# A change to a kernel

A Trainium2 kernel in raw Bass. Each change is traced through the code before it is run; then its result is given, and at the end why.

## The inputs

From the reference program:

~~~python
D_MODEL = 1024
BATCH = 1
SEQ = 1024
DEPTH = 1
CHUNK = 64
WINDOW = 128
WIN_CHUNKS = WINDOW // CHUNK
KEY_BLOCK = WIN_CHUNKS * CHUNK
HEAD_DIM = 64
ATTN_WIDTH = D_MODEL // 2
N_Q_HEADS = ATTN_WIDTH // HEAD_DIM
N_KV_HEADS = 2
Q_PER_KV = N_Q_HEADS // N_KV_HEADS
KV_WIDTH = N_KV_HEADS * HEAD_DIM
POOL_WIDTH = D_MODEL - ATTN_WIDTH
POOL_WINDOWS = (2, 4, 8, 16)
N_POOL_GROUPS = len(POOL_WINDOWS)
POOL_GROUP_DIM = POOL_WIDTH // N_POOL_GROUPS
IN_WIDTH = ATTN_WIDTH + 2 * KV_WIDTH + POOL_WIDTH
MIX_WIDTH = ATTN_WIDTH + POOL_WIDTH
D_FF = -(-8 * D_MODEL // (3 * 256)) * 256
N_BUCKETS = 32
MAX_DISTANCE = 128
EPS = 1e-6
NEG_INF = -1e30
N_MOD = 6
kernel_name = "hybrid_swa_sink_pool_block"
_drawn_inputs = setup_inputs
def setup_inputs(seed: int = 0) -> dict:
    key = jax.random.key(seed)
    ks = jax.random.split(key, 20)
    f32 = jnp.float32
    nrm = lambda k, shape, s: jax.random.normal(k, shape, f32) * s
    return {
        "x": nrm(ks[0], (BATCH, SEQ, D_MODEL), 1.0),
        "c": nrm(ks[1], (BATCH, D_MODEL), 1.0),
        "w_ada": nrm(ks[2], (DEPTH, D_MODEL, N_MOD * D_MODEL), 0.5 * D_MODEL ** -0.5),
        "b_ada": nrm(ks[3], (DEPTH, N_MOD * D_MODEL), 0.1),
        "norm1_gain": 1.0 + nrm(ks[4], (DEPTH, D_MODEL), 0.05),
        "w_in": nrm(ks[5], (DEPTH, D_MODEL, IN_WIDTH), D_MODEL ** -0.5),
        "q_gain": 1.0 + nrm(ks[6], (DEPTH, HEAD_DIM), 0.05),
        "k_gain": 1.0 + nrm(ks[7], (DEPTH, HEAD_DIM), 0.05),
        "attn_sinks": nrm(ks[8], (DEPTH, N_Q_HEADS), 0.5),
        "rel_bias_table": nrm(ks[9], (N_BUCKETS, N_Q_HEADS), 0.5),
        "w_pool": nrm(ks[10], (DEPTH, N_POOL_GROUPS, POOL_GROUP_DIM, POOL_GROUP_DIM), POOL_GROUP_DIM ** -0.5),
        "pool_scale": 1.0 + nrm(ks[11], (DEPTH, POOL_WIDTH), 0.1),
        "attn_out_gain": 1.0 + nrm(ks[12], (DEPTH, ATTN_WIDTH), 0.05),
        "pool_out_gain": 1.0 + nrm(ks[13], (DEPTH, POOL_WIDTH), 0.05),
        "w_out": nrm(ks[14], (DEPTH, MIX_WIDTH, D_MODEL), MIX_WIDTH ** -0.5),
        "norm2_gain": 1.0 + nrm(ks[15], (DEPTH, D_MODEL), 0.05),
        "w_gate": nrm(ks[16], (DEPTH, D_MODEL, D_FF), D_MODEL ** -0.5),
        "w_up": nrm(ks[17], (DEPTH, D_MODEL, D_FF), D_MODEL ** -0.5),
        "w_down": nrm(ks[18], (DEPTH, D_FF, D_MODEL), D_FF ** -0.5),
    }
def setup_inputs(seed=0):
    import zlib
    import numpy as np
    out = dict(_drawn_inputs(seed))
    spreads = {}
    factors = {'norm1_gain': 4.099,
     'q_gain': 8.0,
     'k_gain': 8.0,
     'attn_sinks': 8.0,
     'attn_out_gain': 5.202,
     'pool_out_gain': 5.202,
     'norm2_gain': 4.005}
    for name, (base, spread) in spreads.items():
        noise = np.random.default_rng([zlib.crc32(name.encode()), seed]).standard_normal(out[name].shape)
        drawn = base * np.exp(spread * noise) if base else spread * noise
        out[name] = __import__('jax').numpy.asarray(drawn.astype(out[name].dtype))
    for name, factor in factors.items():
        out[name] = (out[name] * factor).astype(out[name].dtype)
    return out
~~~

## The kernel

This version passes the check below. Parts that the changes do not touch are left out, as marked.

~~~python
import math
from contextlib import ExitStack
import numpy as np
import concourse.bass as bass
from concourse import mybir
ALU = mybir.AluOpType
ACT = mybir.ActivationFunctionType
AX = mybir.AxisListType
F32 = mybir.dt.float32
F32R = mybir.dt.float32r
P = 128
EPS = 1e-6
NEG = -1e30
CHUNK = 64
HD = 64
NQ = 8
NKV = 2
# ... lines 18 to 35 left out
def build_program(nc, x, c, w_ada, b_ada, norm1_gain, w_in, q_gain, k_gain, attn_sinks, rel_bias_table,
                  w_pool, pool_scale, attn_out_gain, pool_out_gain, w_out, norm2_gain, w_gate, w_up,
                  w_down, identity, onehot, inv_count, xt, w_adat, out):
    SEQ, D = x.shape[1], x.shape[2]
    NT = SEQ // P
    KT = D // P
    QW = NQ * HD
    KVW = 2 * NKV * HD
    PW = D - QW
    IN = QW + KVW + PW
    NP = len(WINDOWS)
    NPR = NQ // 2
# ... lines 48 to 50 left out
    HALF = 512
    NH = D // HALF
    RING = 4
# ... lines 54 to 57 left out
    rel_dram = nc.dram_tensor("rel_scratch", (NQ, CHUNK, 3 * CHUNK), F32, kind="Internal").ap()
    mixed_dram = nc.dram_tensor("mixed_scratch", (NT, P, KT * P), F32, kind="Internal").ap()
    bs_dram = nc.dram_tensor("bs_scratch", (4, P, KT // 2, 2, 512), F32, kind="Internal").ap()
    with ExitStack() as ctx:
        def sb(name, shape, dt=F32, at=None):
            return (at or ctx).enter_context(nc.sbuf_tensor(name, shape, dt))
        def sem(name):
            return ctx.enter_context(nc.semaphore(name))
        ident = sb("ident", [P, P])
        ones = sb("ones", [P, P])
        vcol = sb("vcol", [P, 96])
        mod_col = sb("mod_col", [P, 2, KT])
        mod_sum = sb("mod_sum", [P, 4, KT])
        b1 = sb("b1", [P, KT])
        g1bc = sb("g1bc", [P, D])
        g2bc = sb("g2bc", [P, D])
        cact = sb("cact", [P, 3, KT])
        a1 = sb("a1", [P, KT])
# ... lines 76 to 87 left out
        def place(name, shape, offset, dt=F32):
            return nc.alloc_sbuf_tensor_at(name, shape, dt, offset=offset)
        home = {}
# ... lines 91 to 97 left out
        KB = 1024
        BASE = nc.sbuf_base
# ... lines 100 to 103 left out
        wi_hi = place("wi_hi", [P, KT, IN], BASE, F32R)
        wi_raw = place("wi_raw", [P, KT, IN], BASE + 40 * KB)
        wi_lo = place("wi_lo", [P, KT, IN], BASE + 40 * KB, F32R)
# ... lines 107 to 113 left out
        (qkv, p_sb, sq_qk, ss_qk, ms_qk, rs_qk, qn, kn, kT, bias, pext, win_a, win_b, mix_p, wpl, qbd, v_nat,
         v_mix, s_sb, pt_sb, nmax, nmax0, sinkin, sinkex, rowsum, den, rden, sinks, nsinks, mT, sq_m, sq_s,
         acc, crow, bp) = row_of(
# ... lines 117 to 119 left out
            ("bias", [P, 3, NPR, P]), ("pext", [P, 2, NP, HALO + P]), ("win_a", [P, NP, HALO + P]),
            ("win_b", [P, NP, HALO + P]), ("mix_p", [P, NP, P]), ("wpl", [P, NP, P]),
            ("qbd", [P, NPR, 2, 2, CHUNK]), ("v_nat", [P, 2, NKV, 2, HD]), ("v_mix", [P, 3, NKV, 2, HD]),
            ("s_sb", [P, 2, NPR, P]), ("pt_sb", [P, 2, NPR, P]), ("nmax", [P, 2, NPR]),
            ("nmax0", [P, 2, NPR]), ("sinkin", [P, 2, NPR]), ("sinkex", [P, 2, NPR]),
# ... lines 125 to 132 stand in the diff
        rel_sb = pt_sb[0:NQ, 0].rearrange("p a b -> p (a b)")[:, 0:3 * CHUNK]
        invc = pt_sb[:, 0]
# ... lines 135 to 180 left out
        ps = ctx.enter_context(nc.psum_tensor("ps", [P, 8, HALF], F32))
        def bank(b):
            return ps[:, b, :]
        def bank4(b):
            return ps[:, b, :].rearrange("p (a b) -> p a b", a=4)
        C0, N1, BA = 0, KT, 2 * KT
        N2 = BA + 6 * KT
        AO, PO = N2 + KT, N2 + KT + NPR
        QG = PO + NP
        KG = QG + 1
        NV = KG + 1
# ... lines 192 to 200 stand in the diff
        TILES = HALF0 + HALF1
        PARTNER = dict(zip(HALF1, HALF0))
# ... lines 203 to 206 left out
        STREAMED = (T3, T4, B22, T2)
# ... lines 208 to 231 left out
        const_in = sem("const_in")
        c_in = sem("c_in")
        gate_in = sem("gate_in")
# ... lines 235 to 239 left out
        xt2_in = sem("xt2_in")
        stage_in = [sem(f"stage_in{b}") for b in range(RING)]
# ... lines 242 to 252 stand in the diff
        wi_hi_done = sem("wi_hi_done")
# ... lines 254 to 261 left out
        red_done = sem("red_done")
# ... lines 263 to 269 stand in the diff
        pool_chain = sem("pool_chain")
# ... lines 271 to 273 left out
        hhi_done = sem("hhi_done")
# ... lines 275 to 281 stand in the diff
        v_done = sem("v_done")
# ... lines 283 to 295 left out
        ssm_ps = sem("ssm_ps")
        ssm_done = sem("ssm_done")
# ... lines 298 to 327 left out
            return x1_tile(t)[:, n * HALF:(n + 1) * HALF]
# ... lines 329 to 335 stand in the diff
            return stage[:, n % RING, :]
        def first_view(j):
            return ada_in_raw[:, j, :]
# ... lines 339 to 376 left out
        def t_dest(t, w, low):
            if (t, w) in STG_ORDER:
                return stg[STG_ORDER.index((t, w)) % 2][:, low]
            cols = slice(HALF1.index(t) * P, (HALF1.index(t) + 1) * P)
# ... lines 381 to 388 left out
        def _(sp):
            sp.dma_start(vrow[0:KT, :], c[0].rearrange("(r p) -> r p", p=P)).then_inc(c_in, 16)
            sp.dma_start(ident[:, :], identity).then_inc(c_in, 16)
# ... lines 392 to 428 stand in the diff
                    for j in range(KT // 2):
# ... lines 430 to 438 left out
            def load_stream(p, n, first=False):
                src = bs_dram[(STREAMED.index(T2), STREAMED.index(T3), STREAMED.index(T4), STREAMED.index(B22))[n]]
# ... lines 441 to 548 left out
            for n, (t, h) in enumerate(LAST_ADDS):
# ... lines 550 to 552 left out
                cols = slice(h * HALF, (h + 1) * HALF)
# ... lines 554 to 556 left out
        def _(act):
# ... lines 558 to 561 left out
            for v, row, n in ((norm2_gain[0], N2, KT), (attn_out_gain[0], AO, NPR), (pool_out_gain[0], PO, NP)):
                act.dma_start(vrow[row:row + n, :], v.rearrange("(r p) -> r p", p=P)).then_inc(vrow2_in, 16)
# ... lines 564 to 568 left out
            act.activation(vcol[:, 0:N2], bank(7)[:, 0:N2], ACT.Copy).then_inc(vcol_done, 1)
            def small_vectors():
                act.wait_ge(small_ps, 4)
                act.activation(vcol[:, N2:QG], bank(7)[:, N2:QG], ACT.Copy)
                act.activation(vcol[:, KG:NV], bank(7)[:, KG:NV], ACT.Copy)
                act.activation(gmix[:, :], bank(7)[:, AO:AO + KT], ACT.Copy)
# ... lines 575 to 589 stand in the diff
                with nc.allow_non_contiguous_dma(reason="eight sinks"):
                    for h in range(2):
                        act.dma_start(sinks[h * HD:(h + 1) * HD, :],
                                      attn_sinks[0].rearrange("(r h) -> h r", h=2)[h].partition_broadcast(HD)
                                      ).then_inc(const_in, 16)
            def square_x(t):
                act.wait_ge(x_in, 16 * (t + 1))
                act.activation(x_st[:, :], x_st[:, :], ACT.Square, accum_out=ssx[:, t:t + 1]).then_inc(ssx_done, 1)
                if t + 1 < NT:
                    act.wait_ge(ssx_done, t + 1)
                    act.dma_start(x_st[:, :], x_d[(t + 1) * P:(t + 2) * P, :]).then_inc(x_in, 16)
# ... lines 601 to 603 left out
            def h_high(t):
# ... lines 605 to 610 stand in the diff
                act.wait_ge(a1_done, j + 1)
# ... lines 612 to 649 stand in the diff
                act.wait_ge(pt_done, 2 * t + ch + 1)
                if t >= 1:
                    act.wait_ge(pv_done, 2 * (t - 1) + ch + 1)
                act.activation(pt_sb[:, ch], bank4(5 + ch), ACT.Copy).then_inc(pt_evac, 1)
# ... lines 654 to 663 left out
            def exps(a, ch):
                act.wait_ge(nmax_done, 2 * a + ch + 1)
                for r in range(NPR):
                    act.activation(s_sb[:, ch, r, :], s_sb[:, ch, r, :], ACT.Exp,
                                   bias=nmax[:, ch, r:r + 1], accum_out=rowsum[:, ch, r:r + 1])
                act.activation(sinkex[:, ch, :], sinkin[:, ch, :], ACT.Exp).then_inc(exp_done, 1)
            def evac_k(a):
                act.wait_ge(kT_done, a + 1)
                kps = bank(6)[:, 0:2 * P].rearrange("p (k c q) -> p k c q", k=NKV, c=2)
                for ch in range(2):
                    last = act.activation(kT[:, :, a % 2 + 2 * ch, :], kps[:, :, ch, :], ACT.Copy,
                                          scale=vcol[:, KG:KG + 1])
                last.then_inc(kT_evac, 1)
            def evac_ssm(t):
                act.wait_ge(ssm_ps, t + 1)
                act.activation(ssm[:, t, :], bank(4)[:, KVW:KVW + 2], ACT.Copy).then_inc(ssm_done, 1)
            def split_m(t):
                act.wait_ge(piece_in[t], 32)
                act.activation(h_hi[:, :, tok(t)], m_raw[:, :, tok(t)], ACT.Copy).then_inc(mhi_done, 1)
            def wo_high(k):
                act.wait_ge(wo_scaled, k + 1)
                act.activation(wo_hi_row(k), wo_raw[:, k, :], ACT.Copy).then_inc(wo_hi_done, 1)
# ... lines 686 to 691 stand in the diff
                if 0 <= z:
# ... lines 693 to 696 left out
                    act.activation(mT[:, NPR:KT, :], bank4(7), ACT.Copy).then_inc(y_evac, 1)
# ... lines 698 to 732 left out
                if 0 <= z:
# ... lines 734 to 740 left out
                        act.wait_ge(sqs_done, z)
# ... lines 742 to 766 stand in the diff
                    wo_high(1)
# ... lines 768 to 786 left out
            def copy_u(p, o, m, first=False):
# ... lines 788 to 790 left out
                dst = (u2s if o == S2 else u3s)[m]
# ... lines 792 to 883 left out
            for t in range(NT - 1):
# ... lines 885 to 894 left out
                if t - 1 in HALF1:
                    t_high(t - 1, T3)
                    t_high(t - 1, T4)
# ... lines 898 to 904 stand in the diff
                    a_high(0, A12, 0, 0, first=True)
# ... lines 906 to 1038 left out
        def _(pool):
            chain = [0]
            def link(ins):
                chain[0] += 1
                ins.then_inc(pool_chain, 1)
                pool.wait_ge(pool_chain, chain[0])
# ... lines 1045 to 1061 left out
            for it in range(NT + 2):
                a, z = it - 1, it - 2
                if 0 <= a < NT:
# ... lines 1065 to 1074 left out
                    pool.tensor_tensor(win_b[:, 3:, HALO:E], win_a[:, 3:, HALO:E], win_a[:, 3:, HALO - 8:E - 8],
                                       ALU.add).then_inc(win_done, 1)
                if it < NT:
                    pool.wait_ge(ssqk_done, it + 1)
# ... lines 1079 to 1085 stand in the diff
                if 1 <= z:
                    rms_mix(z - 1)
# ... lines 1088 to 1091 left out
            def add_p5(p, g, j):
                pool.wait_ge(v_copied, 4 * p + 2 * g + j + 1)
                for t in (HALF0[2 * g + j], HALF1[2 * g + j]):
                    pool.tensor_tensor(x1_half(t, 1), x1_half(t, 1), p1s[j][:, :], ALU.add).then_inc(pool_evac, 1)
# ... lines 1096 to 1122 left out
        def _(dve):
            chain = [0]
            def link(ins):
                chain[0] += 1
                ins.then_inc(dve_chain, 1)
                dve.wait_ge(dve_chain, chain[0])
# ... lines 1129 to 1133 left out
            def column_sum(piece, row, v, j):
                return dve.scalar_tensor_tensor(out=piece, in0=piece, scalar=1.0, in1=row, op0=ALU.mult, op1=ALU.mult,
                                                accum_out=mod_sum[:, v, j:j + 1])
            def fold(n):
                mm, k = pieces[n]
                piece_landed(dve, n)
                if mm != GATE1:
                    ins = column_sum(piece_view(n), crow[:, :], {SCALE2: 2, SHIFT2: 3}[mm], k)
                elif k == 0:
                    ins = dve.tensor_scalar(acc[:, :], piece_view(n), cact[:, 0, 0:1], None, ALU.mult)
                else:
                    dve.wait_ge(ada_used, n)
                    ins = dve.scalar_tensor_tensor(out=acc[:, :], in0=piece_view(n), scalar=cact[:, 0, k:k + 1],
                                                   in1=acc[:, :], op0=ALU.mult, op1=ALU.add)
                ins.then_inc(ada_used, 1)
            def scale_column(j):
                dve.wait_ge(ada_in[j], 16)
                if j == 0:
                    dve.wait_ge(small_ps, 3)
# ... lines 1153 to 1161 stand in the diff
            def fold_gate2(k):
                dve.wait_ge(stage_in[k % 3], 16 * (len(pieces) // RING + k // 3 + 1))
                if k == 0:
                    dve.tensor_scalar(g2_acc[:, :], g2_stage[:, 0, :], cact[:, 0, 0:1], None, ALU.mult).then_inc(g2_used, 1)
                    return
                dve.wait_ge(g2_used, k)
                dve.scalar_tensor_tensor(out=g2_acc[:, :], in0=g2_stage[:, k % 3, :], scalar=cact[:, 0, k:k + 1],
# ... lines 1169 to 1175 stand in the diff
                                             ALU.add)
                last.then_inc(g2_done, 1)
            def take(mm, banks):
                if mm == GATE1:
                    dve.wait_ge(red_done, 1)
                    dve.wait_ge(gate_in, 32)
# ... lines 1182 to 1194 left out
            def probs(a, ch):
                dve.wait_ge(exp_done, 2 * a + ch + 1)
                link(dve.tensor_tensor(den[:, ch, :], rowsum[:, ch, :], sinkex[:, ch, :], ALU.add))
                link(dve.reciprocal(rden[:, ch, :], den[:, ch, :]))
# ... lines 1199 to 1207 stand in the diff
                dve.memset(bias[:, 2, :, CHUNK:P], NEG).then_inc(bias_done, 1)
                dve.wait_ge(shift_done, 3)
                link(dve.memset(win_b[:, :, 0:1], 0.0))
            def scale_wo(it):
                for k in SCALED[it]:
                    dve.wait_ge(wo_in[k // 4], 16 * 4)
                    dve.scalar_tensor_tensor(out=wo_raw[:, k, :], in0=wo_raw[:, k, :], scalar=gmix[:, k:k + 1],
                                             in1=g1bc[:, :], op0=ALU.mult, op1=ALU.mult).then_inc(wo_scaled, 1)
            def wo_low(k):
                dve.wait_ge(wo_hi_done, k + 1)
                dve.tensor_tensor(wo_lo[:, k, :], wo_raw[:, k, :], wo_hi_row(k).bitcast(F32),
                                  ALU.subtract).then_inc(wo_lo_done, 1)
# ... lines 1220 to 1223 left out
            def mixed_sum(t, part):
# ... lines 1225 to 1234 left out
                dve.scalar_tensor_tensor(out=x1_tile(t), in0=ps[:, b:b + 2, :].rearrange("p a b -> p (a b)"),
                                         scalar=rsm[:, t, part:part + 1], in1=x1_tile(t), op0=ALU.mult,
# ... lines 1237 to 1242 stand in the diff
                dve.wait_ge(hhi_done, KT + t)
                dve.wait_ge(p_chain, t - 1)
                dve.tensor_tensor(ht_lo[:, t % 2], xs_of(t), ht_hi[:, t % 2].bitcast(F32), ALU.subtract
                                  ).then_inc(hlo_done, 1)
            def h_low_block(j, t0, t1):
                dve.wait_ge(hhi_done, blocks_ready(j, t1 - 1))
                dve.scalar_tensor_tensor(out=ht_lo[:, t0:t1, j, :], in0=xs[:, t0:t1, j, :], scalar=a1[:, j:j + 1],
                                         in1=ht_hi[:, t0:t1, j, :].bitcast(F32), op0=ALU.mult, op1=ALU.subtract
# ... lines 1251 to 1259 stand in the diff
                dve.wait_ge(shift_done, 1)
                if t >= 1:
                    dve.wait_ge(qkn_done, t)
                dve.scalar_tensor_tensor(out=qkv[:, 0:QW], in0=q_bank(t), scalar=rsx[:, t:t + 1], in1=bqkv[:, 0:QW],
                                         op0=ALU.mult, op1=ALU.add).then_inc(q_evac, 1)
            def evac_kv(t):
                dve.wait_ge(kv_chain, max(t + 1, 2))
                dve.wait_ge(shift_done, 2)
                if t >= 1:
                    dve.wait_ge(v_done, t)
                    dve.wait_ge(qkn_done, t)
                dve.scalar_tensor_tensor(out=qkv[:, QW:], in0=kv_bank(t), scalar=rsx[:, t:t + 1], in1=bqkv[:, QW:],
                                         op0=ALU.mult, op1=ALU.add).then_inc(kv_evac, 1)
            def evac_p(t):
# ... lines 1274 to 1277 left out
                dve.scalar_tensor_tensor(out=p_sb[:, :], in0=p_bank(t), scalar=rsx[:, t:t + 1], in1=bp[:, :],
                                         op0=ALU.mult, op1=ALU.add).then_inc(p_evac, 1)
            def wi_low(j, cols=slice(0, IN), part=1):
                dve.wait_ge(wi_hi_done, j + part + 1)
# ... lines 1282 to 1304 stand in the diff
            for it in range(NT + 2):
                a, z = it - 1, it - 2
                if it == NT:
                    m_low(0)
                    wo_low(2)
                    wo_low(3)
                if it == NT + 1:
                    wo_low(6)
# ... lines 1313 to 1320 stand in the diff
                    evac_kv(it)
                if 0 <= a < NT:
                    for ch in range(2):
# ... lines 1324 to 1331 left out
                        dve.tensor_tensor(sinkin[:, ch, :], sinks[:, :], nmax[:, ch, :], ALU.add).then_inc(nmax_done, 1)
                        if ch == 0 and prepared(it):
                            h_low(prepared(it))
                if it == NT - 1:
# ... lines 1336 to 1343 stand in the diff
                        dve.wait_ge(set_pool, 2)
                    v = qkv[:, QW + NKV * HD:].rearrange("p (k d) -> p k d", k=NKV)
                    for dst, h in ((v_mix[0:CHUNK, it % 3], slice(0, CHUNK)), (v_mix[CHUNK:P, (it + 1) % 3], slice(CHUNK, P)),
                                   (v_nat[:, it % 2], slice(0, P))):
# ... lines 1348 to 1360 stand in the diff
                    dve.wait_ge(win_done, a + 1)
# ... lines 1362 to 1380 left out
                if it < NT:
                    dve.wait_ge(rsqk_done, it + 1)
                    if it >= 1:
                        dve.wait_ge(kT_done, it)
# ... lines 1385 to 1401 stand in the diff
                        gain_columns(a2, 0, N2)
                if 0 <= z:
# ... lines 1404 to 1408 left out
                    dve.tensor_tensor(sq_s[:, :, :], s[:, :, 0, :], s[:, :, 1, :], ALU.add).then_inc(sqs_done, 1)
                if 1 <= it < NT - 1:
                    evac_q(it + 1)
                if it < NT:
                    for n in range(sum(FOLDS[:it]) if it else 3, sum(FOLDS[:it + 1])):
# ... lines 1414 to 1422 stand in the diff
            def h2_rows(t):
# ... lines 1424 to 1431 left out
            def h2_low(t):
                dve.wait_ge(h2hi_done, HALF0.index(t) + 1)
                dve.tensor_tensor(h_lo[:, :, tok(t)], xn2[XBUF[t]][:, :].rearrange("p (k t) -> p k t", k=KT),
                                  h_hi[:, :, tok(t)].bitcast(F32), ALU.subtract).then_inc(h2_done, 1)
# ... lines 1436 to 1475 left out
            def gate(dst, silu, up, p, number):
# ... lines 1477 to 1481 left out
            def act_sum(d, p):
                a21, a22, a11, a12 = u2s[1][:, :], u3s[1][:, :], silu_sb, p1s[1][:, :]
                if d == D_S1:
                    dve.wait_ge(gated_done, 4 * p + 4)
                    ins = dve.tensor_tensor(D_RAW[D_S1], a21, a22, ALU.add)
                elif d == D_S3:
                    ins = dve.tensor_tensor(D_RAW[D_S3], a11, a21, ALU.subtract)
                elif d == D_S2:
                    dve.wait_ge(d_sum, 4 * p + 1)
                    ins = dve.tensor_tensor(D_RAW[D_S2], D_RAW[D_S1], a11, ALU.subtract)
                else:
                    dve.wait_ge(d_sum, 4 * p + 3)
                    dve.wait_ge(actlo_done, 7 * p + 2)
                    ins = dve.tensor_tensor(D_RAW[D_S4], a12, D_RAW[D_S2], ALU.subtract)
# ... lines 1496 to 1783 left out
        def _(pe):
            def mm3(dst, s_hi, s_lo, m_hi, m_lo, start, stop, onto=False):
                pe.matmul(dst, s_hi, m_hi, start=start, stop=False, skip_group_check=onto)
                pe.matmul(dst, s_hi, m_lo, start=False, stop=False, skip_group_check=onto)
                return pe.matmul(dst, s_lo, m_hi, start=False, stop=stop, skip_group_check=onto)
            def sum_gate1(banks):
                pe.wait_ge(ada_used, KT)
                for n, b in enumerate(banks):
                    last = pe.matmul(bank(b), ones[:, :], acc[:, n * HALF:(n + 1) * HALF], start=True, stop=True)
                last.then_inc(red_done, 1)
            pe.wait_ge(c_in, 32)
            pe.transpose(bank(3)[:, 0:KT], vrow[0:KT, :], ident[0:KT, 0:KT]).then_inc(small_ps, 1)
# ... lines 1796 to 1801 stand in the diff
            for k in range(KT):
                last = pe.transpose(bank4(k // 4)[:, k % 4, :], cact[:, 0, k:k + 1].broadcast_to([P, P]), ident[:, :])
# ... lines 1804 to 1815 left out
            def project_block(t, j, parts=(0, 1, 2)):
                pe.wait_ge(hlo_done, blocks_ready(j, t))
                if j == 0 and t == 1:
                    pe.wait_ge(crow_done, 1)
                chains = ((q_bank(t), Q_COLS, q_chain), (kv_bank(t), KV_COLS, kv_chain), (p_bank(t), P_COLS, p_chain))
                for n in parts:
                    dst, cols, done = chains[n]
                    pe.wait_ge(wi_lo_done, j + 2 if j or n else 1)
                    shared = t == 1 and n == 1
                    last = mm3(dst, ht_hi[:, t, j, :], ht_lo[:, t, j, :], wi_hi[:, j, cols], wi_lo[:, j, cols],
                               j == 0 and not shared, j == KT - 1, n == 1)
                    if j == KT - 1:
                        last.then_inc(done, 1)
            def shift_part(part, js):
# ... lines 1830 to 1858 stand in the diff
                    last = mm3(dst, ht_hi[:, b, k, :], ht_lo[:, b, k, :], wi_hi[:, k, cols], wi_lo[:, k, cols],
# ... lines 1860 to 1905 left out
            for it in range(NT + 2):
# ... lines 1907 to 1944 left out
                if 0 <= z and it != NT:
# ... lines 1946 to 1952 stand in the diff
                    if a >= 1:
                        pe.wait_ge(pt_evac, 2 * a)
                    for g in range(NKV):
                        last = pe.transpose(bank(6)[:, g * P:(g + 1) * P], kn[:, g].rearrange("p a d -> p (a d)"),
# ... lines 1957 to 1980 left out
                if it == NT - 1:
                    pe.wait_ge(kv_evac, it)
# ... lines 1983 to 1988 left out
                    out_chain(1, 0)
# ... lines 1990 to 1996 stand in the diff
            def transpose_x2(t):
# ... lines 1998 to 2005 left out
            for t in range(1, NT):
# ... lines 2007 to 2018 left out
                if t == NT - 3:
# ... lines 2020 to 2026 stand in the diff
                for k in range(KT // 2):
                    last = mm3(bank(dst[m]), r[:, 0, k, :], r[:, 1, k, :], h_hi[:, k0 + k, tokens], h_lo[:, k0 + k, tokens],
# ... lines 2029 to 2226 left out
~~~

## The check

Each version is built for the chip and then run in the instruction-level simulator with its race detector on. The run must end, and the outputs must be finite and agree with the reference within bounds. A version can fail by a data race, a semaphore race, a deadlock, NaN or inf, wrong values, a read of memory that it has not written, or a refusal by the build. The simulator fills memory that was never written with NaN and refuses most reads of bytes that still belong to an earlier tile.

## Change 1, to the kernel above

~~~diff
--- before.py
+++ after.py
@@ -125,8 +125,9 @@
             ("rowsum", [P, 2, NPR]), ("den", [P, 2, NPR]), ("rden", [P, 2, NPR]), ("sinks", [P, NPR]),
             ("nsinks", [P, NPR]), ("mT", [P, KT, P]), ("sq_m", [P, KT, P]), ("sq_s", [P, 2, P]),
             ("acc", [P, D]), ("crow", [P, D]), ("bp", [P, PW]))
-        sh_hi = place("sh_hi", [P, KT, P], home["s_sb"], F32R)
-        sh_lo = place("sh_lo", [P, KT, P], home["win_a"], F32R)
+        sh = place("sh", [P, KT, 2], home["s_sb"], F32R)
+        shrow_q = place("shrow_q", [2, QW], home["win_a"])
+        shrow_kp = place("shrow_kp", [2, KVW + PW], home["s_sb"] + 64)
         vrow = mT[:, 0, :]
         onehot_sb = sq_m[0:BUCKETS, 0:2, :].rearrange("p a b -> p (a b)")[:, 0:3 * CHUNK]
         table_sb = sq_m[0:BUCKETS, 2, 0:NQ]
@@ -192,9 +193,9 @@
         SCALE1, SHIFT1, GATE1, SHIFT2, SCALE2, GATE2 = 1, 0, 2, 3, 4, 5
         BG = (GATE1, SCALE2, SHIFT2)
         pieces = [(mm, k) for mm in BG for k in range(KT)]
-        FOLDS = (5, 3, 4, 4, 4, 4, 0, 0)
+        FOLDS = (3, 4, 4, 5, 5, 3, 0, 0)
         SCALED = ((), (), (), (), (), (0, 1), (2, 3, 4), (5,), (6, 7))
-        TAKEN = {2: GATE1, 4: SCALE2, 6: SHIFT2}
+        TAKEN = {3: GATE1, 5: SCALE2, 6: SHIFT2}
         assert sum(FOLDS) == len(BG) * KT
         HALF0 = (0, 1, 3, 5)
         HALF1 = (2, 4, 6, 7)
@@ -242,11 +243,11 @@
         ada_in = [sem(f"ada_in{k}") for k in range(KT)]
         cact_done = sem("cact_done")
         crow_done = sem("crow_done")
-        a1_done, shift_sum = sem("a1_done"), sem("shift_sum")
+        scale_sum, a1_done, shift_sum = sem("scale_sum"), sem("a1_done"), sem("shift_sum")
+        b1_done = sem("b1_done")
         ada_used = sem("ada_used")
         g2_used = sem("g2_used")
         g2_acc_done = sem("g2_acc_done")
-        g2_red_done = sem("g2_red_done")
         g2_done = sem("g2_done")
         shhi_done, shlo_done, shift_ps, shift_done = sem("shhi_done"), sem("shlo_done"), sem("shift_ps"), sem("shift_done")
         piece_in = [sem(f"piece_in{k}") for k in range(KT)]
@@ -263,7 +264,7 @@
         mod_done = sem("mod_done")
         rel_done = sem("rel_done")
         rel_out = sem("rel_out")
-        bias_in = sem("bias_in")
+        shrow_done = sem("shrow_done")
         bias_done = sem("bias_done")
         wpl_done = sem("wpl_done")
         dve_chain = sem("dve_chain")
@@ -275,7 +276,6 @@
         hlo_done = sem("hlo_done")
         q_chain, kv_chain, p_chain = sem("q_chain"), sem("kv_chain"), sem("p_chain")
         q_evac, kv_evac, p_evac = sem("q_evac"), sem("kv_evac"), sem("p_evac")
-        sqqk_done = sem("sqqk_done")
         ssqk_done = sem("ssqk_done")
         rsqk_done = sem("rsqk_done")
         qkn_done = sem("qkn_done")
@@ -329,7 +329,7 @@
         def wo_hi_row(k):
             return wo_hi[k // 4][:, k % 4, :]
         def prepared(it):
-            return it + 1 if 3 <= it < NT - 1 else None
+            return it + 1 if 2 <= it < NT - 1 else None
         def out_banks(t, part):
             return 0 if part == 0 and t >= 1 else 2
         def piece_view(n):
@@ -392,37 +392,47 @@
             def load_scale(j):
                 sp.dma_start(first_view(j), wat_d[SCALE1 * D + j * P:SCALE1 * D + (j + 1) * P, :]).then_inc(ada_in[j], 16)
             def load_shift(j):
-                sp.wait_ge(a1_done, j + 1)
+                sp.wait_ge(scale_sum, j + 1)
                 sp.dma_start(first_view(j), wat_d[SHIFT1 * D + j * P:SHIFT1 * D + (j + 1) * P, :]).then_inc(ada_in[j], 16)
             def load_wi(j):
                 sp.dma_start(wi_raw[:, j, :], win_d[j * P:(j + 1) * P, :]).then_inc(piece_in[j], 16)
             def load_xt(t):
                 sp.dma_start(xs_of(t), xt[t]).then_inc(xt2_in if t == 2 else xt_in[t % 2], 16)
             load_scale(0)
+            load_wi(0)
             load_xt(0)
-            load_wi(0)
             load_xt(1)
             sp.dma_start(onehot_sb, onehot).then_inc(table_in, 16)
             sp.dma_start(table_sb, rel_bias_table).then_inc(table_in, 16)
             for j in range(1, KT):
                 load_scale(j)
                 load_wi(j)
-                if j >= 2:
-                    load_shift(j - 2)
+                if j >= 3:
+                    load_shift(j - 3)
+                if j == 4:
+                    sp.wait_ge(rel_done, 1)
+                    sp.dma_start(rel_dram, rel_sb.unsqueeze(1).broadcast_to([NQ, CHUNK, 3 * CHUNK])).then_inc(rel_out, 16)
                 if j == 5:
                     sp.dma_start(x_st[:, :], x_d[0:P, :]).then_inc(x_in, 16)
-            load_shift(KT - 2)
-            load_shift(KT - 1)
-            sp.wait_ge(rel_done, 1)
+            for j in range(KT - 3, KT):
+                load_shift(j)
             load_xt(2)
-            sp.dma_start(g1bc[:, :], b_ada[0, GATE1 * D:(GATE1 + 1) * D].partition_broadcast(P)).then_inc(gate_in, 16)
-            sp.dma_start(g2bc[:, :], b_ada[0, GATE2 * D:(GATE2 + 1) * D].partition_broadcast(P)).then_inc(gate_in, 16)
+            sp.wait_ge(rel_out, 16)
+            for h in range(2):
+                sp.dma_start(bias[h * CHUNK:(h + 1) * CHUNK, 0],
+                             bass.AP(rel_dram.tensor, h * CHUNK * 3 * CHUNK + CHUNK - 1,
+                                     [[3 * CHUNK - 1, CHUNK], [2 * CHUNK * 3 * CHUNK, NPR], [1, P]])).then_inc(const_in, 16)
+            sp.dma_start(invc[:, :, :], inv_count.partition_broadcast(P)).then_inc(const_in, 16)
             sp.wait_ge(hlo_done, KT + 1)
             load_xt(3)
-            sp.wait_ge(shift_sum, KT)
             for n, (mm, k) in enumerate(pieces):
-                if n >= RING:
+                if n < RING:
+                    sp.wait_ge(shift_sum, KT - RING + n + 1)
+                else:
                     sp.wait_ge(ada_used, n - RING + 1)
+                if n == RING:
+                    for bc, gate in ((g1bc, GATE1), (g2bc, GATE2)):
+                        sp.dma_start(bc[:, :], b_ada[0, gate * D:(gate + 1) * D].partition_broadcast(P)).then_inc(gate_in, 16)
                 src = wa_d[k * P:(k + 1) * P, mm * D:(mm + 1) * D] if mm == GATE1 else wat_d[mm * D + k * P:mm * D + (k + 1) * P, :]
                 sp.dma_start(piece_view(n), src).then_inc(stage_in[n % RING], 16)
                 if (mm, k) == (GATE1, KT - 1):
@@ -575,15 +585,7 @@
                 act.activation(vcol[:, QG:QG + 1], bank(7)[:, QG:QG + 1], ACT.Copy, scale=HD ** -0.5).then_inc(vcol_done, 1)
                 act.wait_ge(small_ps, 5)
                 act.activation(rel_sb, bank(6)[0:NQ, 0:3 * CHUNK], ACT.Copy).then_inc(rel_done, 1)
-                act.wait_ge(rel_done, 1)
-                act.dma_start(rel_dram, rel_sb.unsqueeze(1).broadcast_to([NQ, CHUNK, 3 * CHUNK])).then_inc(rel_out, 16)
             def constants():
-                act.wait_ge(rel_out, 16)
-                for h in range(2):
-                    act.dma_start(bias[h * CHUNK:(h + 1) * CHUNK, 0],
-                                  bass.AP(rel_dram.tensor, h * CHUNK * 3 * CHUNK + CHUNK - 1,
-                                          [[3 * CHUNK - 1, CHUNK], [2 * CHUNK * 3 * CHUNK, NPR], [1, P]])).then_inc(bias_in, 16)
-                act.dma_start(invc[:, :, :], inv_count.partition_broadcast(P)).then_inc(const_in, 16)
                 act.dma_start(wpl[:, :, :], w_pool[0].rearrange("g c d -> c g d")).then_inc(const_in, 16)
                 act.dma_start(psc_bc, pool_scale[0].rearrange("(g d) -> g d", g=NP).partition_broadcast(P)
                               ).then_inc(const_in, 16)
@@ -605,6 +607,12 @@
                 act.wait_ge(xs_done, t - 1)
                 act.wait_ge(p_chain, t - 1)
                 act.activation(ht_hi[:, t % 2], xs_of(t), ACT.Copy).then_inc(hhi_done, 1)
+            def gain_column(j):
+                if j == 0:
+                    act.wait_ge(b1_done, 1)
+                act.wait_ge(scale_sum, j + 1)
+                act.activation(a1[:, j:j + 1], mod_sum[:, 0, j:j + 1], ACT.Identity, scale=vcol[:, N1 + j:N1 + j + 1],
+                               bias=b1[:, j:j + 1]).then_inc(a1_done, 1)
             def h_high_block(j, t0, t1):
                 if j == 0:
                     xt_landed(act, t0)
@@ -612,38 +620,49 @@
                 act.activation(ht_hi[:, t0:t1, j, :], xs[:, t0:t1, j, :], ACT.Copy, scale=a1[:, j:j + 1]).then_inc(hhi_done, 1)
             def shift_high(j):
                 act.wait_ge(shift_sum, j + 1)
-                act.activation(sh_hi[:, j, :], mod_sum[:, 1, j:j + 1].broadcast_to([P, P]), ACT.Identity,
+                act.activation(sh[:, j, 0:1], mod_sum[:, 1, j:j + 1], ACT.Identity,
                                bias=vcol[:, BA + SHIFT1 * KT + j:BA + SHIFT1 * KT + j + 1]).then_inc(shhi_done, 1)
             def square_qk(t):
                 act.wait_ge(q_evac, t + 1)
                 act.wait_ge(kv_evac, t + 1)
                 if t >= 1:
-                    act.wait_ge(ssqk_done, t)
-                act.activation(sq_qk[:, :, :].rearrange("p h d -> p (h d)"), qkv[:, 0:QW + NKV * HD], ACT.Square
-                               ).then_inc(sqqk_done, 1)
+                    act.wait_ge(rsqk_done, t)
+                for h in range(NQ + NKV):
+                    last = act.activation(sq_qk[:, h, :], qkv[:, h * HD:(h + 1) * HD], ACT.Square, accum_out=ss_qk[:, h:h + 1])
+                last.then_inc(ssqk_done, 1)
+            def shift_row(part):
+                act.wait_ge(shift_ps, part + 1)
+                dst, src = ((shrow_q[:, :], bank(5)[0:2, :]), (shrow_kp[:, 0:KVW], bank(6)[0:2, 0:KVW]),
+                            (shrow_kp[:, KVW:], bank(7)[0:2, :]))[part]
+                act.activation(dst, src, ACT.Copy).then_inc(shrow_done, 1)
             def keep_shift(part):
-                act.wait_ge(shift_ps, part + 1)
+                act.wait_ge(shift_ps, part + 4)
                 dst, src = ((bqkv[:, 0:QW], bank(5)), (bqkv[:, QW:], bank(6)[:, 0:KVW]), (bp[:, :], bank(7)))[part]
                 act.activation(dst, src, ACT.Copy).then_inc(shift_done, 1)
             def wi_high(j, cols=slice(0, IN)):
                 act.wait_ge(piece_in[j], 16)
                 act.activation(wi_hi[:, j, cols], wi_raw[:, j, cols], ACT.Copy).then_inc(wi_hi_done, 1)
+            gain_column(0)
             wi_high(0, slice(0, QW))
             h_high_block(0, 0, 1)
-            act.activation(crow[:, :], ps[:, 0:2, :].rearrange("p a b -> p (a b)"), ACT.Copy).then_inc(crow_done, 1)
             wi_high(0, slice(QW, IN))
             h_high_block(0, 1, 2)
-            for j in range(1, KT):
+            act.activation(crow[:, :], ps[:, 0:2, :].rearrange("p a b -> p (a b)"), ACT.Copy).then_inc(crow_done, 1)
+            wi_high(1)
+            gain_column(1)
+            h_high_block(1, 0, 2)
+            for j in range(2, KT):
+                gain_column(j)
                 h_high_block(j, 0, 2)
                 wi_high(j)
                 if j == 2:
                     small_vectors()
-                if j == 4:
+                if j >= 4:
+                    shift_high(j - 4)
+                if j == 5:
                     constants()
-                if j >= 3:
-                    shift_high(j - 3)
             square_x(0)
-            for j in range(KT - 3, KT):
+            for j in range(KT - 4, KT):
                 shift_high(j)
             h_high(2)
             def evac_pt(t, ch):
@@ -686,6 +705,9 @@
             for it in range(NT + 2):
                 a, z = it - 1, it - 2
                 if it == 0:
+                    shift_row(0)
+                    shift_row(1)
+                    shift_row(2)
                     keep_shift(0)
                     keep_shift(1)
                     keep_shift(2)
@@ -742,25 +764,22 @@
                     act.activation(sq_m[:, :, :], mT[:, :, :], ACT.Square).then_inc(sqm_done, 1)
                 if it == NT - 1:
                     wo_high(2)
-                if it < NT - 1:
-                    square_qk(it)
-                if it == 0:
-                    h_high(3)
                 if it < NT - 1 and prepared(it):
                     h_high(prepared(it))
+                if it == 0:
+                    square_qk(0)
+                    square_x(1)
                 if 1 <= z and it < NT - 1:
                     evac_ssm(z - 1)
                 if 0 <= a < NT and it < NT:
                     exps(a, 0)
+                    square_qk(it)
                     exps(a, 1)
                 if it == NT - 1:
-                    square_qk(it)
                     act.wait_ge(kv_evac, NT)
                     wo_high(3)
                 if 1 <= z and it >= NT - 1:
                     evac_ssm(z - 1)
-                if it == 0:
-                    square_x(1)
                 if it == NT - 2:
                     act.wait_ge(hlo_done, KT + NT - 1)
                     wo_high(0)
@@ -898,7 +917,7 @@
                     t_high(t - 1, T2)
                     t_high(t - 1, T1)
                 if t == 5:
-                    act.wait_ge(g2_red_done, 1)
+                    act.wait_ge(red_done, 2)
                     a_high(0, A11, 0, 0, first=True)
                     a_high(0, A11, 1, 0, first=True)
                     act.wait_ge(oa_chain, NT)
@@ -1079,7 +1098,7 @@
                     rsqrt_mean(rs_qk[:, :], ms_qk[:, :], ss_qk[:, :], HD, rsqk_done)
                 if it == 0:
                     rms_x(1)
-                    pool.wait_ge(const_in, 16 * 5)
+                    pool.wait_ge(const_in, 16 * 7)
                     pool.tensor_tensor(wpl[:, :, :], wpl[:, :, :], psc_bc, ALU.mult).then_inc(wpl_done, 1)
                 if it + 2 < NT:
                     rms_x(it + 2)
@@ -1153,9 +1172,7 @@
                 elif j == 1:
                     dve.wait_ge(crow_done, 1)
                 row = ps[:, 0:2, :].rearrange("p a b -> p (a b)") if j == 0 else crow[:, :]
-                link(column_sum(first_view(j), row, 0, j))
-                dve.tensor_scalar(a1[:, j:j + 1], mod_sum[:, 0, j:j + 1], b1[:, j:j + 1], vcol[:, N1 + j:N1 + j + 1],
-                                  ALU.add, ALU.mult).then_inc(a1_done, 1)
+                column_sum(first_view(j), row, 0, j).then_inc(scale_sum, 1)
             def shift_column(j):
                 dve.wait_ge(ada_in[j], 32)
                 column_sum(first_view(j), crow[:, :], 1, j).then_inc(shift_sum, 1)
@@ -1169,7 +1186,7 @@
                                          in1=g2_acc[:, :], op0=ALU.mult, op1=ALU.add
                                          ).then_inc(g2_used if k < KT - 1 else g2_acc_done, 1)
             def take_gate2():
-                dve.wait_ge(g2_red_done, 1)
+                dve.wait_ge(red_done, 2)
                 dve.wait_ge(gate_in, 32)
                 for n in range(NH):
                     last = dve.tensor_tensor(g2bc[:, n * HALF:(n + 1) * HALF], g2bc[:, n * HALF:(n + 1) * HALF], bank(6 + n),
@@ -1199,9 +1216,8 @@
                 dve.tensor_tensor(s_sb[:, ch], s_sb[:, ch], rden[:, ch, :].unsqueeze(2).broadcast_to([P, NPR, P]),
                                   ALU.mult).then_inc(prob_done, 1)
             def bias_tiles():
-                dve.wait_ge(const_in, 16 * 5)
+                dve.wait_ge(const_in, 16 * 7)
                 dve.tensor_scalar(nsinks[:, :], sinks[:, :], -1.0, None, ALU.mult)
-                dve.wait_ge(bias_in, 32)
                 dve.tensor_copy(bias[:, 1, :, 0:CHUNK], bias[:, 0, :, CHUNK:P])
                 dve.tensor_copy(bias[:, 1, :, CHUNK:P], bias[:, 0, :, 0:CHUNK])
                 dve.tensor_copy(bias[:, 2, :, 0:CHUNK], bias[:, 0, :, CHUNK:P])
@@ -1237,6 +1253,7 @@
                                          op1=ALU.add).then_inc(done, 1)
             def scale_x(t):
                 xt_landed(dve, t)
+                dve.wait_ge(a1_done, KT)
                 dve.tensor_tensor(xs_of(t), xs_of(t), a1[:, :].unsqueeze(2).broadcast_to([P, KT, P]), ALU.mult
                                   ).then_inc(xs_done, 1)
             def h_low(t):
@@ -1251,9 +1268,9 @@
                                          ).then_inc(hlo_done, 1)
             def shift_low(j):
                 dve.wait_ge(shhi_done, j + 1)
-                dve.scalar_tensor_tensor(out=sh_lo[:, j, :], in0=mod_sum[:, 1, j:j + 1].broadcast_to([P, P]),
+                dve.scalar_tensor_tensor(out=sh[:, j, 1:2], in0=mod_sum[:, 1, j:j + 1],
                                          scalar=vcol[:, BA + SHIFT1 * KT + j:BA + SHIFT1 * KT + j + 1],
-                                         in1=sh_hi[:, j, :].bitcast(F32), op0=ALU.add, op1=ALU.subtract).then_inc(shlo_done, 1)
+                                         in1=sh[:, j, 0:1].bitcast(F32), op0=ALU.add, op1=ALU.subtract).then_inc(shlo_done, 1)
             def evac_q(t):
                 dve.wait_ge(q_chain, t + 1)
                 dve.wait_ge(rsx_done, t + 1)
@@ -1282,23 +1299,29 @@
                 dve.tensor_tensor(wi_lo[:, j, cols], wi_raw[:, j, cols], wi_hi[:, j, cols].bitcast(F32),
                                   ALU.subtract).then_inc(wi_lo_done, 1)
             dve.wait_ge(vcol_done, 1)
-            link(dve.tensor_scalar(b1[:, :], vcol[:, BA + SCALE1 * KT:BA + (SCALE1 + 1) * KT], 1.0, None, ALU.add))
+            dve.scalar_tensor_tensor(out=b1[:, :], in0=vcol[:, BA + SCALE1 * KT:BA + (SCALE1 + 1) * KT], scalar=1.0,
+                                     in1=vcol[:, N1:N1 + KT], op0=ALU.add, op1=ALU.mult).then_inc(b1_done, 1)
             scale_column(0)
             wi_low(0, slice(0, QW), 0)
             h_low_block(0, 0, 1)
             wi_low(0, slice(QW, IN))
             h_low_block(0, 1, 2)
-            for j in range(1, KT):
-                scale_column(j)
-                if j >= 3:
-                    shift_column(j - 3)
+            scale_column(1)
+            wi_low(1)
+            h_low_block(1, 0, 2)
+            scale_column(2)
+            for j in range(2, KT):
+                if j >= 4:
+                    shift_column(j - 4)
                 h_low_block(j, 0, 2)
-                if j >= 3:
-                    shift_low(j - 3)
+                if j + 1 < KT:
+                    scale_column(j + 1)
                 wi_low(j)
-            for j in range(KT - 3, KT):
+                if j >= 4:
+                    shift_low(j - 4)
+            for j in range(KT - 4, KT):
                 shift_column(j)
-                if j > KT - 3:
+                if j > KT - 4:
                     shift_low(j - 1)
             scale_x(2)
             shift_low(KT - 1)
@@ -1313,8 +1336,11 @@
                     wo_low(7)
                     m_low(2)
                 if it == 0:
+                    h_low(2)
+                    fold(0)
+                    fold(1)
+                    fold(2)
                     evac_q(0)
-                    h_low(2)
                 if prepared(it):
                     scale_x(prepared(it))
                 if it in (0, 2, 3, 4, 5, 6):
@@ -1336,8 +1362,7 @@
                     evac_kv(it)
                     scale_wo(it)
                 if it < NT:
-                    dve.wait_ge(sqqk_done, it + 1)
-                    dve.tensor_reduce(ss_qk[:, :], sq_qk[:, :, :], AX.X, ALU.add).then_inc(ssqk_done, 1)
+                    dve.wait_ge(kv_evac, it + 1)
                     if it >= 2:
                         dve.wait_ge(pv_done, 2 * (it - 1))
                     if it == 0:
@@ -1348,13 +1373,6 @@
                         n = h.stop - h.start
                         last = dve.tensor_copy(dst, v[h].unsqueeze(2).broadcast_to([n, NKV, 2, HD]))
                     last.then_inc(v_done, 1)
-                if it == 0:
-                    scale_x(3)
-                    fold(0)
-                    h_low(3)
-                    fold(1)
-                    bias_tiles()
-                    fold(2)
                 if it == NT:
                     m_low(1)
                 if 0 <= a < NT:
@@ -1385,17 +1403,20 @@
                     qv = qkv[:, 0:QW].rearrange("p (h d) -> p h d", d=HD)
                     kv = qkv[:, QW:QW + NKV * HD].rearrange("p (h d) -> p h d", d=HD)
                     dve.tensor_tensor(qn[:, :, :], qv, rs_qk[:, 0:NQ].unsqueeze(2).broadcast_to([P, NQ, HD]), ALU.mult)
-                    for d in range(2):
-                        last = dve.tensor_tensor(kn[:, :, d, :], kv,
-                                                 rs_qk[:, NQ:].unsqueeze(2).broadcast_to([P, NKV, HD]), ALU.mult)
-                    last.then_inc(qkn_done, 1)
+                    dve.tensor_tensor(kn[:, :, :, :], kv.unsqueeze(2).broadcast_to([P, NKV, 2, HD]),
+                                      rs_qk[:, NQ:].unsqueeze(2).unsqueeze(3).broadcast_to([P, NKV, 2, HD]), ALU.mult
+                                      ).then_inc(qkn_done, 1)
                 if it == 0:
                     evac_p(0)
                     dve.wait_ge(wpl_done, 1)
                     evac_q(1)
                     evac_kv(1)
+                    bias_tiles()
                 if 1 <= it < NT:
                     evac_p(it)
+                if it == NT - 1:
+                    wo_low(0)
+                    wo_low(1)
                 if it in TAKEN:
                     take(TAKEN[it], (0, 1))
                     if TAKEN[it] == SCALE2:
@@ -1414,9 +1435,6 @@
                         fold(n)
                     if it < NT - 1:
                         scale_wo(it)
-                if it == NT - 2:
-                    wo_low(0)
-                    wo_low(1)
                 if it == NT:
                     scale_wo(it)
                     mixed_sum(1, 0)
@@ -1796,6 +1814,9 @@
             def keep_busy(n):
                 for _ in range(n):
                     pe.matmul(bank(2)[:, 0:P], ones[:, :], ones[:, :], start=True, stop=True)
+            def keep_busy_gap(n):
+                for _ in range(n):
+                    pe.matmul(bank(6)[:, 0:P], ones[:, :], ones[:, :], start=True, stop=True)
             pe.wait_ge(vrow_in, 16 * 2)
             pe.transpose(bank(7)[:, 0:N2], vrow[0:N2, :], ident[0:N2, 0:N2]).then_inc(small_ps, 1)
             pe.wait_ge(cact_done, 1)
@@ -1830,29 +1851,38 @@
                 dst, cols = ((bank(5), Q_COLS), (bank(6)[:, 0:KVW], KV_COLS), (bank(7), P_COLS))[part]
                 for j in js:
                     pe.wait_ge(shlo_done, j + 1)
-                    last = mm3(dst, sh_hi[:, j, :], sh_lo[:, j, :], wi_hi[:, j, cols], wi_lo[:, j, cols],
-                               j == 0, j == KT - 1)
+                    pe.matmul(dst[0:2, :], sh[:, j, :], wi_hi[:, j, cols], start=j == 0, stop=False, skip_group_check=True)
+                    last = pe.matmul(dst[0:1, :], sh[:, j, 0:1], wi_lo[:, j, cols], start=False, stop=j == KT - 1,
+                                     skip_group_check=True)
                 if KT - 1 in js:
                     last.then_inc(shift_ps, 1)
+            def shift_rows(part):
+                dst, src = ((bank(5), shrow_q[:, :]), (bank(6)[:, 0:KVW], shrow_kp[:, 0:KVW]), (bank(7), shrow_kp[:, KVW:]))[part]
+                pe.wait_ge(shrow_done, part + 1)
+                pe.matmul(dst, ones[0:2, :], src, start=True, stop=True).then_inc(shift_ps, 1)
             def project_first():
                 for j in range(KT - 1):
                     project_block(0, j)
                     project_block(1, j)
+                    if j == 0:
+                        keep_busy_gap(8)
                     if j == 1:
                         small_vectors()
-                    if j >= 3:
-                        if j == 3:
+                    if j >= 4:
+                        if j == 4:
                             pe.wait_ge(vcol_done, 2)
                             pe.wait_ge(rel_done, 1)
                         for part in range(3):
-                            shift_part(part, (j - 3,))
+                            shift_part(part, (j - 4,))
                 project_block(0, KT - 1)
-                project_block(1, KT - 1, (1,))
-                for part in range(3):
-                    shift_part(part, (KT - 4,))
+                for j in (KT - 5, KT - 4):
+                    for part in range(3):
+                        shift_part(part, (j,))
                 for part in range(3):
                     shift_part(part, range(KT - 3, KT))
-                project_block(1, KT - 1, (0, 2))
+                project_block(1, KT - 1, (1, 0, 2))
+                for part in range(3):
+                    shift_rows(part)
             def project(t, dst, cols, done, rows=range(KT)):
                 b = t % 2
                 for k in rows:
@@ -1946,7 +1976,7 @@
                     if z == 0:
                         pe.wait_ge(q_evac, 2)
                         pe.wait_ge(p_evac, 2)
-                    if it == 3:
+                    if it == 4:
                         pe.wait_ge(mod_done, 1)
                     attend(z, 0)
                 if 0 <= a < NT:
@@ -1990,7 +2020,7 @@
                 if 3 <= it < NT:
                     pe.wait_ge(p_evac, it)
                     project(it, p_bank(it), slice(QW + KVW, IN), p_chain)
-                if it == 2:
+                if it == 3:
                     pe.wait_ge(o_evac, 2 * z + 2)
                     sum_gate1((0, 1))
             out_rows(0, 1, (6, 7))
@@ -2020,7 +2050,7 @@
                     pe.wait_ge(g2_acc_done, 1)
                     for n in range(NH):
                         last = pe.matmul(bank(6 + n), ones[:, :], g2_acc[:, n * HALF:(n + 1) * HALF], start=True, stop=True)
-                    last.then_inc(g2_red_done, 1)
+                    last.then_inc(red_done, 1)
             def product(p, o, m, par, dst, start, tokens, k0):
                 pe.wait_ge(a_lo, prod(p, o, m))
                 r = ring[m][(par + pos(p, o)) % 2]
~~~

### Trace

1. Hunks in order.
 - `sh` [P,KT,2] on `s_sb`, `shrow_q` on `win_a`, `shrow_kp` at `s_sb`+64.
 - `FOLDS` and `TAKEN` are changed.
 - Semaphores `scale_sum`, `b1_done`, `shrow_done` are added; `g2_red_done`, `bias_in`, `sqqk_done` are removed.
 - `prepared` starts at 2.
 - SP: shift loads wait on `scale_sum`; the rel store, bias and `invc` DMAs move to SP; ring entry is staged over `shift_sum`; the gate biases move.
 - ACT: `gain_column`, narrow `shift_high`, `square_qk` with accumulators, `shift_row`, `keep_shift` on `shift_ps` 4 to 6, new order.
 - `const_in` counts go to 7. DVE: `scale_column` without `a1`, reordered lead-in, `bias_tiles` later, `kn` in one instruction, `wo_low(0/1)` later.
 - PE: `keep_busy_gap`, `shift_part` on 2 rows, `shift_rows`, `sum_gate1` at `it == 3`, gate 2 uses `red_done`.

2. Space. `sh` takes 8*2*4 = 64 bytes. `shrow_kp` takes (256+512)*4 = 3072 bytes from 64, ending at 3136; `s_sb` holds 4096. `shrow_q` is 2048 bytes and `win_a` holds at least 4*128*4. No overlap among the three, and both regions are otherwise idle until scores and windows begin.

3. Is the gain right? Before: (sum + b + 1)*gain. Now `b1` = (b+1)*gain and `a1` = sum*gain + `b1`, the same. ACT's `gain_column(0)` waits `b1_done`; DVE had waited `vcol_done`, so `vcol[:, 0:N2]` is complete. Each column waits `scale_sum` j+1. `h_high_block` keeps `act.wait_ge(a1_done, j + 1)`, DVE's block low waits `hhi_done`, and `scale_x` has a new `a1_done` KT wait. Every reader of `a1` is covered.

4. PSUM banks 0 and 1 in the lead-in. DVE `scale_column(0)` reads them, then increments `scale_sum`; ACT reads them for `crow` only after `gain_column(0)` waited for that. Two reading engines never meet. PE writes tile 1 after `crow_done`. `scale_column(1)` waits `crow_done`, which ACT gives before `wi_high(1)`; no ACT step before it needs column 1. No cycle.

5. SP load order. `load_shift(j)` waits `scale_sum` j+1, which DVE gives after its wait for 16 on `ada_in[j]`, so the second 16 cannot satisfy the first wait and the buffer is read out. At j=4 SP waits `rel_done`; ACT gives it at j=2 in `small_vectors`, PE's part is at j=1, and those need loads 0, 1 and 2, all issued. `load_xt(2)` still comes after `rel_done`. `invc` overlays `rel_sb`, but `sp.wait_ge(rel_out, 16)` means the store has landed, so the read is over.

6. `const_in`: formerly invc, wpl, psc, two sinks = 5. Now two bias DMAs more = 7. Both printed waits ask 112, the full total, so no partial meeting.

7. Ring entry. n=0 waits `shift_sum` 5, n=3 waits 8. If stage slot n is `ada_in_raw` row 4+n, row 4 has been read at count 5; if it is row n, that is also covered. The line placing `stage` is left out; nothing printed contradicts this.

8. Shift product. PE writes `dst[0:2]` with start at j=0, then row 0 with `wi_lo`. By the Trainium skill's PSUM page the start clears bits for the bank and quadrant, and later non-start writes add where bits are set; row 0 and row 1 belong to one group with no second start. Row 0 = hi*(wi_hi+wi_lo), row 1 = lo*wi_hi. j coverage: 0,1,2 in the loop, 3,4 next, then 5,6,7: each once. The ones[0:2] matmul sums both rows into all 128 partitions. It waits `shrow_done` part+1, after ACT's read of the bank. `shift_ps` reaches 3 by parts and 6 by rows; `keep_shift` waits 4, 5, 6. The last operand has M=1 in float32r; the Trainium skill does not say that is refused.

9. `keep_busy_gap` writes bank 6 at j=0. The rel product and KV shift enter bank 6 later on the same PE queue, and matmuls complete in order. ACT reads bank 6 first after `small_ps` 5. Closed.

10. `square_qk`: ten accumulations into `ss_qk`, gated for t≥1 by `rsqk_done` t, so Pool has read the old values. The increment is on the last; ACT's queue is strict FIFO, the form `exps` already has. `qkv` is overwritten only after `qkn_done`, which follows `rsqk_done` and thus the squares. With it=1: `exps(0,0)`, `square_qk(1)` needs `q_evac` 2 and `kv_evac` 2, both given in DVE it=0. At it=7 `square_qk(7)` needs `kv_evac` 8; DVE does `evac_kv(7)` after both `nmax`, before any need of `exps(a,1)`.

11. Tile 3 moves to it=2. `scale_x(3)`, `h_high(3)` (xs_done 2, p_chain 2), `h_low(3)` follow the pattern of tile 4 at it=3; `evac_q(3)` is at the end of it=2. DVE it=1 takes q of tile 2 with `evac_q(2)`, and `h_low(2)` stands at it=0.

12. Folds: cumulative 3, 7, 11, 16, 21, 24. GATE1 needs 8 by it=3: 11. SCALE2 needs 16 by it=5: 21. SHIFT2 needs 24 by it=6: 24. PE sums at it=3 after `o_evac` 4, and the next attend at it=4 waits `mod_done`, so banks 0 and 1 are protected. `gate_in` totals 32, issued at n=4 after `ada_used` 1. `red_done` goes 1 then 2, both from PE in order.

13. `kn`: out and both inputs are three element dims [2,2,64], the 3-D tensor-tensor form; values unchanged.

14. Does `bias_tiles`, now after `evac_p(0)`, lose order for `win_b[:, :, 0:1]`? Pool's window code for tile 0 is at its it=1 and its opening waits are left out. The memset is linked before any DVE work of it=1. No printed line shows Pool passing it earlier; this stays an open but unproven place.

15. `wo_low(0)` and `wo_low(1)` move behind `evac_p(7)`. Could PE at it=7 need them before `p` of tile 7? `mixed_sum(1,0)` stands at it=NT, and `wo_low(2)`, `wo_low(3)` already run at NT, so a full attention-half chain cannot have stood before that projection. Counts stay in k order. The remaining PE lines are left out.

16. Weighing: no printed line yields a fault. The riskiest new access is PE overwriting banks 5 to 7 with the broadcast of the shift rows while ACT reads them; `pe.wait_ge(shrow_done, part + 1)` closes it. Residual risk is the `win_b` memset order and the late `wo_low`. The forecast is a pass.

Verdict before the run: it passes the check (chance of passing: 75 in 100).

### Result

The version failed with a data race.

~~~text
PsumBankConflict: PSUM bank conflict (core 0): Activation READ(ps) and the earlier PE WRITE(ps) both use PSUM bank 4, partitions 0-31, and nothing orders them: the earlier instruction is PE instruction #427 and engine Activation is only synchronized with PE instructions through #403.
Prior Instruction I-5168 :  PE Matmult out=[dt.float32@ps_set+2048:[[4096, 128], [1, 256]]] in=[dt.float32r@wi_hi_49_set+9472:[[10240, 128], [1, 256]], dt.float32r@ht_lo_53_set+1920:[[2048, 128], [1, 128]]] start_tensor_calc=False stop_tensor_calc=True tile_size=(128, 128) tile_position=(0, 0)  update:S[kv_chain]++1
Current Instruction I-831 : ACT Activation wait:S[ssm_ps]>=1 out=[dt.float32@ssm_set:[[16, 128], [1, 2]]] in=[dt.float32@ps_set+2304:[[4096, 128], [1, 2]], 0, 1, 0] func=ActivationFunctionType.Copy  update:S[ssm_done]++1
~~~

## Trying a fix

Activation's `evac_ssm(0)` reads bank 4, columns 256 and 257, after only `ssm_ps` 1. The PE write, #427, ends a `kv_chain` group in columns 0 to 255. Its `ht_lo` offset 1920 is 1*1024 + 7*128, an odd tile's last row. `evac_ssm(0)` runs at `it == 3`, so it is likely tile 3; Activation is synchronized only through #403. Before the change `square_qk(3)` stood ahead of that read, and its wait for `kv_evac` 4 covered tile 3's chain and DVE's read of bank 4. Moving `square_qk(it)` between the two `exps` removed that order for `it` 3 to 6. A repair can restore the wait before the read. `kv_chain` alone would leave DVE's `evac_kv` unordered. Keeping `evac_ssm` before `exps(a, 0)` preserves later order. At `NT - 1` the `kv_evac` wait stands.

~~~diff
--- before.py
+++ after.py
@@ -771,4 +771,5 @@
                     square_x(1)
                 if 1 <= z and it < NT - 1:
+                    act.wait_ge(kv_evac, it + 1)
                     evac_ssm(z - 1)
                 if 0 <= a < NT and it < NT:
~~~

`kv_evac` `it + 1` follows both the PE chain of tile `it` and DVE's read, so neither meets the ACT read in bank 4. DVE runs `evac_kv(it)` before the `nmax` work of the same `it`, and the old `square_qk` wait stood even earlier, so a new deadlock is unlikely. Memory and counts are unchanged. The remaining risk is another order that the moved `square_qk`, the late `wo_low` or the `win_b` memset gave up in left-out code. Chance of passing: 77 in 100.

The patched version passed the check.

The run confirms that the `kv_evac` wait removes the conflict and that no second fault appears in the simulator; the patched version was not run on a chip. The patch cures the fault. It keeps the new place of `square_qk(it)` and gives up only the freedom of `evac_ssm` at `it` 3 to 6 to start before `evac_kv(it)`. The step behind it, `exps(a, 0)`, already waits for `nmax_done`, which DVE gives after `evac_kv(it)` in those iterations. That the pair concerns tile 3 rests partly on left-out lines, as the try says with "likely".

## Why change 1 failed

The deciding rule is in the Trainium skill's PSUM page: engines must be ordered by bank and quadrant, and accesses to disjoint columns of one bank still collide. Two reading engines collide as well, which is why DVE's read in `evac_kv` counts too. Before the change, the `kv_evac` wait inside `square_qk(it)` protected `evac_ssm(z - 1)`. A chip would be harmed if the two overlapped: an error status and wrong read data.

The trace in hindsight. Step 10 went wrong. It tested `square_qk` only for its own data, `ss_qk` and `qkv`, and for blocking `exps(a,1)`. It never asked which Activation instructions had relied on `act.wait_ge(kv_evac, t + 1)`. Nor did any step visit `evac_ssm(z - 1)`, the instruction that the move left in front of that wait.

The printed code showed part of the danger; the definition of `kv_bank` is left out, and only the message shows that the KV result lies in bank 4. `evac_ssm` reads `bank(4)` at column `KVW`, the first column past a KV result, and its only wait is `ssm_ps`. In the iteration `NT - 1`, `act.wait_ge(kv_evac, NT)` still stands before it. Step 9 checked bank 6 and step 16 banks 5 to 7; bank 4 was not examined.

Step 16's "no printed line yields a fault" falls with this. The open places in steps 14 and 15, the `win_b` memset and the late `wo_low`, are not in the reported pair; the patched version keeps both and raised nothing in the simulator.

To carry over. When a helper is moved later on an engine's queue, list its semaphore waits and check every instruction that it no longer precedes for any memory that those waits protected. For PSUM, count the whole bank and quadrant and not just the columns read.
